# A change to a kernel

A Trainium2 kernel in Tile. Each change is traced through the code before it is run; then its result is given, and at the end why.

## The inputs

From the reference program:

~~~python
D_MODEL = 1024
BATCH = 1
SEQ = 512
DEPTH = 1
GRID_W = 64
CTX_LEN = 256
D_A = D_MODEL
HEAD_A = 64
H_A = D_A // HEAD_A
R_W = 64
R_A = 64
R_G = 128
SHIFT_W = 3
GN_EPS = 64e-5
D_B = D_MODEL
CHUNK = 128
G_B = 8
C_B = D_B // G_B
N_EXP = 16
CAP_FACTOR = 2
D_FF = 2 * D_MODEL
N_RWKV = 3 * D_A + 2 * R_W + 2 * R_A + R_G
N_IN = N_RWKV + 2 * D_B + 2 * D_MODEL
ALPHA = (2 * DEPTH) ** 0.25
BETA = (8 * DEPTH) ** -0.25
LN_EPS = 1e-5
kernel_name = "hybrid_rwkv7_gmlp_ecmoe_diffusion_block"
_first_inputs = setup_inputs
_narrow_inputs = setup_inputs
~~~

The reference program's inputs, by name, type and shape:

~~~text
x: float32 [1, 512, 1024]
c: float32 [1, 1024]
ctx: float32 [1, 256, 1024]
c_ctx: float32 [1024]
ada_w: float32 [1, 1024, 6144]
ada_b: float32 [1, 6144]
w_in: float32 [1, 1024, 7552]
shift_conv: float32 [1, 3, 3456]
w0: float32 [1, 2, 1024]
w2: float32 [1, 2, 64, 1024]
a0: float32 [1, 2, 1024]
a2: float32 [1, 2, 64, 1024]
g2: float32 [1, 128, 1024]
k_k: float32 [1, 1024]
k_a: float32 [1, 1024]
r_k: float32 [1, 16, 64]
lnx_g: float32 [1, 1024]
lnx_b: float32 [1, 1024]
sgu_ln_g: float32 [1, 1024]
sgu_ln_b: float32 [1, 1024]
sgu_w: float32 [1, 8, 128, 128]
sgu_b: float32 [1, 8, 128]
w_branch_a: float32 [1, 1024, 1024]
w_branch_b: float32 [1, 1024, 1024]
w_out: float32 [1, 1024, 1024]
ln1_g: float32 [1, 1024]
ln1_b: float32 [1, 1024]
router_w: float32 [1, 1024, 16]
exp_w1: float32 [1, 16, 1024, 2048]
exp_w3: float32 [1, 16, 1024, 2048]
exp_w2: float32 [1, 16, 2048, 1024]
ln2_g: float32 [1, 1024]
ln2_b: float32 [1, 1024]
~~~

## The kernel

This version passes the check below. Parts that the changes do not touch are left out, as marked.

~~~python
from contextlib import ExitStack
import concourse.bass as bass
import concourse.tile as tile
from concourse import mybir
from concourse._compat import with_exitstack
F32 = mybir.dt.float32
F32R = mybir.dt.float32r
I32 = mybir.dt.int32
AF = mybir.ActivationFunctionType
OP = mybir.AluOpType
AX = mybir.AxisListType
PSUM = bass.MemoryType.PSUM
DRAM = bass.MemoryType.DRAM
D = 1024
KT = 8
TL = 512
TC = 256
TT = TL + TC
C = 64
NCX = TC // C
NCL = TL // C
NC = NCX + NCL
NE = 16
FF = 2048
ALPHA = 2.0 ** 0.25
LN_EPS = 1e-5
GN_EPS = 64e-5
DEC = float(__import__("math").exp(-0.5))
BUFS = {"w": 3, "s": 11, "k4": 33}
PC = {}
_n = 0
for _k, _w in (("w0", 16), ("a0", 16), ("k_k", 8), ("k_a", 8), ("lnx_g", 8), ("lnx_b", 8), ("r_k", 8),
               ("shift", 81), ("ada_b", 16)):
    PC[_k] = _n
    _n += _w
NPC = _n
ROWS = ["sgu_ln_g", "sgu_ln_b", "sgu_b", "ln1_g", "ln1_b", "ln2_g", "ln2_b"]
@with_exitstack
def block_kernel(es: ExitStack, tc, x, ctx, cT, ada_w, ada_b, pc, rows, w_ch, w_vs, w2, a2, g2, sgu_w,
                 wba, wbb, w_out, rw, e1, e3, e2, out):
    nc = tc.nc
    V, S, G, PE, SY = nc.vector, nc.scalar, nc.gpsimd, nc.tensor, nc.sync
    cp = es.enter_context(tc.tile_pool(name="const", bufs=1))
    sm = es.enter_context(tc.tile_pool(name="small", bufs=2))
    big = es.enter_context(tc.tile_pool(name="big", bufs=1))
    pp = es.enter_context(tc.tile_pool(name="ps", bufs=8, space=PSUM))
    dp = es.enter_context(tc.tile_pool(name="dr", bufs=1, space=DRAM))
    es.enter_context(tc.manual_schedule())
    cnt = [0]
    def nm(p):
        cnt[0] += 1
        return f"{p}{cnt[0]}"
    def T(shape, name="t", dt=F32, tag="k4"):
        return big.tile(shape, dt, name=nm(name), tag=tag, bufs=BUFS[tag])
    def P(name="p"):
        return pp.tile([128, 512], F32, name=nm(name), tag="ps")
    def mm(o, l, r, start=True, stop=True):
        PE.matmul(o, l, r, start=start, stop=stop, skip_group_check=True)
    def mm3(o, l, r, start, stop):
        mm(o, l[0], r[0], start, False)
        mm(o, l[0], r[1], False, False)
        mm(o, l[1], r[0], False, stop)
    cTt = cp.tile([128, KT, 2], F32, name="cTt")
    SY.dma_start(cTt, cT)
    pcol = cp.tile([128, NPC], F32, name="pcol")
    SY.dma_start(pcol, pc)
    def col(name, i):
        j = PC[name] + i
        return pcol[:, j:j + 1]
    jp = T([128, 128], "jp", I32)
    G.iota(jp, pattern=[[1, 128]], base=0, channel_multiplier=-1)
    ident = cp.tile([128, 128], F32, name="ident")
    V.tensor_scalar(ident, jp, 0.0, None, op0=OP.is_equal)
    bones = cp.tile([128, 128], F32, name="bones")
    V.memset(bones, 0.0)
    V.memset(bones[0:64, 0:64], 1.0)
    V.memset(bones[64:128, 64:128], 1.0)
    jd = T([128, 64], "jd", I32)
    js = T([128, 64], "js", I32)
# ... lines 80 to 82 left out
    mS = cp.tile([128, 64], F32, name="mS")
    mF = cp.tile([128, 64], F32, name="mF")
    mR = cp.tile([128, 64], F32, name="mR")
    V.tensor_scalar(mS, jd, 0.0, None, op0=OP.is_gt)
    V.tensor_scalar(mF, jd, 0.0, None, op0=OP.is_ge)
    V.tensor_scalar(mR, js, 63.0, None, op0=OP.is_lt)
    rmask = T([128, TT], "rmask")
    G.memset(rmask, 1.0)
    G.memset(rmask[:, ::C], 0.0)
    iotas = cp.tile([128, 64], F32, name="iotas")
    G.iota(iotas, pattern=[[1, 64]], base=0, channel_multiplier=0, allow_small_or_imprecise_dtypes=True)
    omka = cp.tile([128, KT], F32, name="omka")
    V.tensor_scalar(omka, pcol[:, PC["k_a"]:PC["k_a"] + 8], -1.0, 1.0, op0=OP.mult, op1=OP.add)
    gC = cp.tile([128, 2, NC, KT], F32, name="gC")
    def rstd(v, n, eps):
        a = sm.tile([128, n], F32, name=nm("rv"), tag=f"rv{n}")
        y = sm.tile([128, n], F32, name=nm("ry"), tag=f"ry{n}")
        t = sm.tile([128, n], F32, name=nm("rt"), tag=f"rt{n}")
        V.tensor_scalar(a, v, eps, None, op0=OP.add)
        S.activation(t, a, AF.Sqrt)
        V.reciprocal(y, t)
        V.tensor_mul(t, y, y)
        V.tensor_mul(t, t, a)
        V.tensor_scalar(t, t, -0.5, 1.5, op0=OP.mult, op1=OP.add)
        V.tensor_mul(y, y, t)
        return y
    def ln_stats(xt, mv):
        st = sm.tile([128, 2, 6], F32, name=nm("st"), tag="st")
        for h in range(2):
            V.bn_stats(st[:, h, :], xt[:, h * 512:h * 512 + 512])
        V.bn_aggr(mv, st)
    def split(t, shape, eng=None):
        h = T(shape, "H", F32R)
        l = T(shape, "L", F32R)
        S.activation(h, t, AF.Copy)
        (eng or G).tensor_tensor(l, t, h.bitcast(F32), OP.subtract)
        return h, l
    class WStream:
        def __init__(self, srcs, ahead=3, pre=1, eng=None):
            self.srcs, self.ahead, self.pre, self.eng = srcs, ahead, pre, eng
            self.raw, self.hl, self.plain = {}, {}, ()
            self.nl = self.ns = 0
        def load_to(self, n):
            while self.nl < min(n, len(self.srcs)):
                t = T([128, 1024], "w", tag="w")
                SY.dma_start(t, self.srcs[self.nl])
                self.raw[self.nl] = t
                self.nl += 1
        def split_to(self, n):
            while self.ns < min(n, len(self.srcs)):
                self.load_to(self.ns + 1)
                if self.ns not in self.plain:
                    self.hl[self.ns] = split(self.raw.pop(self.ns), [128, 1024], self.eng)
                self.ns += 1
        def get(self, n):
            self.load_to(n + 1 + self.ahead)
            self.split_to(n + 1 + self.pre)
            return self.hl.pop(n)
        def take(self, n):
            self.load_to(n + 1 + self.ahead)
            return self.raw.pop(n)
    sP = cp.tile([128, KT, 32], F32, name="sP")
    V.memset(sP, 0.0)
    S.activation(sP[:, :, 0:2], cTt, AF.Silu)
    md = cp.tile([128, 2, KT, 2], F32, name="md")
    adab_col = pcol[:, PC["ada_b"]:PC["ada_b"] + 16].rearrange("p (a b) -> p a b", a=2)
    xts = []
    mv6 = cp.tile([128, 6, 2], F32, name="mv6")
    for i in range(6):
        xt = T([128, D], "x")
        SY.dma_start(xt, ctx[i * 128:(i + 1) * 128, :] if i < 2 else x[(i - 2) * 128:(i - 1) * 128, :])
        xts.append(xt)
    def ada_load(n, tag="k4"):
        ws = []
        for q in range(4):
            w = T([128, 2, 512], "adaw", tag=tag)
            SY.dma_start(w, ada_w[:, 2 * q:2 * q + 2, n * 512:(n + 1) * 512])
            ws.append(w)
        return ws
    def ada_chunk(ws):
        p = P("ada")
        for k in range(KT):
            g = k % 4
            mm(p[32 * g:32 * g + 32, :], sP[:, k, :], ws[k // 2][:, k % 2, :], start=(k < 4), stop=(k >= 4))
        a = T([128, 512], "adao")
        S.activation(a, p, AF.Copy)
        return a
    aw = [ada_load(n) for n in range(4)]
    for i in range(6):
        ln_stats(xts[i], mv6[:, i, :])
    r6 = rstd(mv6[:, :, 1], 6, LN_EPS)
    for i in range(6):
        V.tensor_scalar(xts[i], xts[i], mv6[:, i, 0:1], r6[:, i:i + 1], op0=OP.subtract, op1=OP.mult)
    for n in range(4):
        a = ada_chunk(aw[n])
        p = P("adt")
        for b in range(4):
            PE.transpose(p[:, b * 128:b * 128 + 128], a[:, b * 128:b * 128 + 128], ident)
        which, b0 = divmod(n * 4, 8)
        dst = md[:, which, b0:b0 + 4, :]
        V.tensor_reduce(dst, p.rearrange("p (b g m) -> p b m g", b=4, g=4)[:, :, 0:2, :], AX.X, OP.add)
        V.tensor_tensor(dst, dst, adab_col[:, which, b0:b0 + 4, None].to_broadcast([128, 4, 2]), OP.add)
        if which == 1:
            V.tensor_scalar(dst, dst, 1.0, None, op0=OP.add)
    zorder = [24, 25, 26]
    for ct in range(KT):
        zorder += [8 + ct, 16 + ct, ct]
    zorder += [27 + g for g in range(8)]
    wsrc = [w_ch[t].rearrange("p k n -> p (k n)") for t in zorder]
    ZV = 27
    wsrc[ZV:ZV] = [w_vs[n, :, 2 * q:2 * q + 2, :].rearrange("p a b -> p (a b)") for n in range(2) for q in range(4)]
    ZU = ZV + 8
    ZG = ZU + 8
    plain = set()
    for j in range(KT):
        wsrc += [t.rearrange("p k n -> p (k n)") for t in (w_ch[43 + j], wbb[j], w_ch[35 + j])]
        for k in range(4 * j, 4 * j + 4):
            plain.add(len(wsrc))
            wsrc.append(ada_w[:, k % 8, 2048 + (k // 8) * 1024:3072 + (k // 8) * 1024])
    zw = WStream(wsrc, ahead=2, pre=1)
    zw.plain = plain
    zw.load_to(3)
    w2p, a2p = [], []
    for d in range(2):
        for lst, src, nme in ((w2p, w2, "w2p"), (a2p, a2, "a2p")):
            t = T([128, D], nme)
            G.memset(t[64 - 64 * d:128 - 64 * d, :], 0.0)
            SY.dma_start(t[64 * d:64 * d + 64, :], src[d])
            lst.append(t)
    zw.split_to(1)
    hL = [[T([128, 2, TL], "hL", F32R, tag="s") for _ in range(4)] for _ in range(2)]
    hC = [[T([128, 4, TC], "hC", F32R) for _ in range(2)] for _ in range(2)]
    def hl(k):
        return hL[0][k // 2][:, k % 2, :], hL[1][k // 2][:, k % 2, :]
    def hc(k):
        return hC[0][k // 4][:, k % 4, :], hC[1][k // 4][:, k % 4, :]
    for k in range(KT):
        for (dst, i0, n, j) in ((hl(k), 2, 4, 0), (hc(k), 0, 2, 1)):
            p = P("ht")
            w = n * 128
            for i in range(n):
                PE.transpose(p[:, i * 128:i * 128 + 128], xts[i0 + i][:, k * 128:k * 128 + 128], ident)
            t = T([128, TL], "hf")
            V.tensor_scalar(t[:, :w], p[:, :w], md[:, 1, k, j:j + 1], md[:, 0, k, j:j + 1], op0=OP.mult, op1=OP.add)
            S.activation(dst[0], t[:, :w], AF.Copy)
            G.tensor_tensor(dst[1], t[:, :w], dst[0].bitcast(F32), OP.subtract)
    def zmm(w, want_ctx):
        wh, wl = (t.rearrange("p (k n) -> p k n", k=KT) for t in w)
        pl = P("zl")
        pc_ = P("zc") if want_ctx else None
        for k in range(KT):
            st, sp = k == 0, k == KT - 1
            hh, hlo = hl(k)
            mm(pl, wh[:, k, :], hh, st, False)
            mm(pl, wh[:, k, :], hlo, False, False)
            if want_ctx:
                ch_, cl = hc(k)
                mm(pc_[:, :TC], wh[:, k, :], ch_, st, False)
                mm(pc_[:, :TC], wh[:, k, :], cl, False, False)
                mm(pc_[:, :TC], wl[:, k, :], ch_, False, sp)
            mm(pl, wl[:, k, :], hh, False, sp)
        return pl, pc_
    def shifted(n, want_ctx, name):
        t = zorder[n]
        pl, pc_ = zmm(zw.get(n), want_ctx)
        o = T([128, TT if want_ctx else TL], name)
        w0c, w1c, w2c = (col("shift", i * 27 + t) for i in range(3))
        for (pz, off, n) in ((pc_, 0, TC), (pl, TC if want_ctx else 0, TL)):
            if pz is None:
                continue
            S.activation(o[:, off:off + n], pz[:, :n], AF.Identity, scale=w1c)
            V.scalar_tensor_tensor(o[:, off + 1:off + n], pz[:, 0:n - 1], w0c, o[:, off + 1:off + n],
                                   op0=OP.mult, op1=OP.add)
            V.scalar_tensor_tensor(o[:, off:off + n - 1], pz[:, 1:n], w2c, o[:, off:off + n - 1],
                                   op0=OP.mult, op1=OP.add)
        return o
    dwt = shifted(0, True, "dw")
    S.activation(dwt, dwt, AF.Tanh)
    dat = shifted(1, True, "da")
    sdg = cp.tile([128, TL], F32, name="sdg")
    dg = shifted(2, False, "dg")
    S.activation(sdg, dg, AF.Sigmoid)
    Ad_ = dp.tile([2, KT, 128, NC, C], F32, name="Ald")
    Rd_ = dp.tile([2, KT, 128, NCL, C], F32, name="Rhd")
    Xd_ = dp.tile([2, KT, 128, NC, 2, C], F32, name="Xkd")
    Vd = [dp.tile([TT, D], F32, name=f"Vd{d}") for d in range(2)]
    Bd = dp.tile([KT, 128, TL], F32, name="Bd")
    spills = []
    def flush():
        for a, b in spills:
            SY.dma_start(a, b)
        spills.clear()
    def ch(ap):
        return ap.rearrange("p (c n) -> p c n", n=C)
    def both(l, r):
        p1, p2 = P("b1"), P("b2")
        mm(p1, l, r[:, TC:TT])
        mm(p2[:, :TC], l, r[:, 0:TC])
        return ((p2[:, :TC], slice(0, TC)), (p1, slice(TC, TT)))
    st_ = {}
    def z_k(ct):
        s = st_[ct] = {}
        s["k"] = shifted(3 + 3 * ct, True, "kt")
        s["sq"] = T([128, TT], "sq")
        S.activation(s["sq"], s["k"], AF.Square, scale=col("k_k", ct))
    def z_v(ct):
        vt = st_[ct]["v"] = shifted(4 + 3 * ct, True, "vt")
        vr = st_[ct]["vr"] = T([128, TT], "vr")
        V.tensor_copy(vr.rearrange("p (a b) -> p a b", b=128), vt.rearrange("p (a b) -> p a b", b=128)[:, :, ::-1])
    def z_r(ct):
        st_[ct]["r"] = shifted(5 + 3 * ct, False, "rt")
    def prep_a(ct):
        s = st_[ct]
        cs = slice(ct * 128, ct * 128 + 128)
        for d in range(2):
            s["a", d] = T([128, TT], "a")
            s["g", d] = T([128, TT], "sg")
            for p, sl_ in both(a2p[d][:, cs], dat):
                S.activation(s["a", d][:, sl_], p, AF.Sigmoid, bias=col("a0", d * 8 + ct))
            for p, sl_ in both(w2p[d][:, cs], dwt):
                S.activation(s["g", d][:, sl_], p, AF.Sigmoid, bias=col("w0", d * 8 + ct))
        rs = s["sq"]
        pr = both(bones, rs)
        for p, sl_ in pr:
            V.tensor_scalar(rs[:, sl_], p, 1e-12, None, op0=OP.max)
        S.activation(rs, rs, AF.Ln)
        S.activation(rs, rs, AF.Exp, scale=-0.5)
        V.scalar_tensor_tensor(rs, s["k"], col("k_k", ct), rs, op0=OP.mult, op1=OP.mult)
        s["kk"] = rs
    def prep_v(ct):
        s = st_[ct]
        cs = slice(ct * 128, ct * 128 + 128)
        for d, src in enumerate((s["v"], s.pop("vr"))):
            vs = T([128, 6, 128], "vs")
            for lo, n in ((0, 4), (4, 2)):
                p = P("vT")
                for i in range(n):
                    t0 = (lo + i) * 128
                    PE.transpose(p[:, i * 128:i * 128 + 128], src[:, t0:t0 + 128], ident)
                S.activation(vs[:, lo:lo + n, :], p[:, :n * 128].rearrange("p (a b) -> p a b", a=n), AF.Copy)
            spills.append((Vd[d][:, cs].rearrange("(a p) n -> p a n", p=128), vs))
    def prep_b(ct, d):
        s = st_[ct]
        kt, rt, kk, a, sg = s["k"], s["r"], s["kk"], s["a", d], s["g", d]
        def rv(ap):
            return ap[:, ::-1] if d else ap
        kd = T([128, TT], "kd")
        V.tensor_scalar(kd, a, col("k_a", ct), omka[:, ct:ct + 1], op0=OP.mult, op1=OP.add)
        V.tensor_mul(kd, kd, kt)
        G.tensor_mul(a, a, kk)
        L = T([128, TT], "L")
        V.tensor_tensor_scan(L, rmask, rv(sg), 0.0, OP.mult, OP.add)
        Ge = T([128, NC, C + 1], "Ge")
        G.memset(Ge[:, :, 0:1], 1.0)
        S.activation(Ge[:, :, 1:], ch(L), AF.Exp, scale=-DEC)
        S.activation(L, L, AF.Exp, scale=DEC)
        V.tensor_copy(gC[:, d, :, ct], Ge[:, :, C])
        if d == 0:
            rk = T([128, TL], "rk")
            V.scalar_tensor_tensor(rk, rt, col("r_k", ct), kd[:, TC:], op0=OP.mult, op1=OP.mult)
            s["rk"] = rk
        ro = T([128, NCL, C], "ro")
        if d == 0:
            G.tensor_mul(ro, Ge[:, NCX:, 1:], ch(rt))
        else:
            G.tensor_mul(ro, Ge[:, 0:NCL, 0:C][:, ::-1, ::-1], ch(rt))
        V.tensor_mul(sg, L, rv(kd))
        V.tensor_mul(L, L, rv(a))
        al = T([128, NC, C], "al")
        V.tensor_mul(al, Ge[:, :, 0:C], ch(rv(kk)) if d == 0 else ch(kk)[:, ::-1, ::-1])
        spills.append((Ad_[d, ct], al))
        spills.append((Rd_[d, ct], ro))
        for e in range(2):
            h = slice(e * 64, e * 64 + 64)
            spills.append((Xd_[d, ct, h, :, e, :], ch(L)[h]))
            spills.append((Xd_[d, ct, h, :, 1 - e, :], ch(sg)[h]))
    def prep_bonus(ct):
        s = st_[ct]
        pb = P("bon")
        mm(pb, bones, s["rk"])
        bo = T([128, TL], "bo")
        V.tensor_mul(bo, pb, s["v"][:, TC:])
        spills.append((Bd[ct], bo))
    vg = []
    def z_vs(n, i):
        if i == 0:
            st_["ws"] = [zw.get(ZV + 4 * n + q) for q in range(4)]
        if n == 0:
            vg.append(T([128, D], "vg"))
        p = P("zv")
        for k in range(KT):
            hh, hlo = (t[:, i * 128:i * 128 + 128] for t in hl(k))
            wh, wl = (t.rearrange("p (a b) -> p a b", a=2)[:, k % 2, :] for t in st_["ws"][k // 2])
            mm3(p, (hh, hlo), (wh, wl), k == 0, k == KT - 1)
        S.activation(vg[i][:, n * 512:n * 512 + 512], p, AF.Gelu)
    for ct in range(KT):
        z_k(ct)
        if ct > 0:
            prep_a(ct - 1)
            prep_v(ct - 1)
        z_v(ct)
        if ct > 0:
            prep_b(ct - 1, 0)
        z_r(ct)
        if ct > 0:
            prep_bonus(ct - 1)
            prep_b(ct - 1, 1)
            st_.pop(ct - 1)
        flush() if ct > 1 else None
    prep_a(KT - 1)
    prep_v(KT - 1)
    for i in range(4):
        z_vs(0, i)
    prep_b(KT - 1, 0)
    prep_bonus(KT - 1)
    prep_b(KT - 1, 1)
    st_.pop(KT - 1)
    zw.eng = V
    for i in range(4):
        z_vs(1, i)
    flush()
    st_.pop("ws")
    steps = [(0, s) for s in range(NCX)] + [(1, s) for s in range(NCL)]
    nst = len(steps)
    def cidx(si, d):
        lat, s = steps[si]
        n = NCL if lat else NCX
        return lat, (n - 1 - s if d else s)
    def uidx(si, d):
        lat, c = cidx(si, d)
        c += NCX if lat else 0
        return NC - 1 - c if d else c
    Asd = dp.tile([nst // 2, 2, 2, 2, 2, KT, 32, 32], F32, name="Asd")
    Xsd = dp.tile([nst // 2, 2, 2, 2, 2, KT, 32, 32], F32, name="Xsd")
    Xpd = dp.tile([nst // 2, 2, 2, 2, KT, 32, 32], F32, name="Xpd")
    tmpi = [cp.tile([128, 256], F32, name=f"tmpi{i}") for i in range(2)]
    AL, XX, AP_, TP, X1, BK, RO, UV, SV = {}, {}, {}, {}, {}, {}, {}, {}, {}
    def halves(e):
        return (slice(0, 64), slice(64, 128)) if e == 0 else (slice(64, 128), slice(0, 64))
    def prep_load(si):
        for d in range(2):
            u = uidx(si, d)
            al = T([128, 2, KT, C], "al")
            xx = T([128, KT, 2, C], "xx")
            for e in range(2):
                own, oth = halves(e)
                G.memset(al[oth, e], 0.0)
                SY.dma_start(al[own, e], Ad_[d, :, own, u, :].rearrange("c p n -> p c n"))
            SY.dma_start(xx.rearrange("p c s n -> p c (s n)"),
                         Xd_[d, :, :, u].rearrange("c p s n -> p c (s n)"))
            AL[si, d], XX[si, d] = al, xx
    def prep(si, d):
# ... lines 435 to 438 left out
        for b in range(2):
# ... lines 440 to 444 left out
            for e in range(2):
                own, oth = halves(e)
                S.activation(ap[own, cc, :], p[own, :, e, :], AF.Copy)
                V.tensor_tensor(al[oth, e, cc, :], p[oth, :, e, :],
                                mS[oth, None, :].to_broadcast([64, 4, C]), OP.mult)
    def wave_out(si):
        w, s = divmod(si, 2)
        av = AP_[si].rearrange("p d c i -> p (d c) i")
        for e in range(2):
            for h in range(2):
                r0 = e * 64 + h * 32
                SY.dma_start(Asd[w, h, s, e].rearrange("d c j i -> j (d c) i"), av[r0:r0 + 32, :, h * 32:h * 32 + 32])
    RS = 6
    inv = {"gen": None}
    def pump(n):
        while n > 0 and inv["gen"] is not None:
            if next(inv["gen"], None) is None:
                inv["gen"] = None
            n -= 1
    def rank1(eng, Dt, X, tm, r0, j, m):
        n = 31 - j
        tv = tm[:, :m * n].rearrange("p (m i) -> p m i", m=m)
        eng.tensor_tensor(tv, Dt[:, j, None, j + 1:].to_broadcast([128, m, n]),
                          X[:, 0:m, j:j + 1].to_broadcast([128, m, n]), OP.mult)
        eng.tensor_tensor(X[:, 0:m, j + 1:], X[:, 0:m, j + 1:], tv, OP.subtract)
    def wave(w):
        Dt = T([128, 32, 32], "Dt")
        SY.dma_start(Dt, Asd[w].rearrange("h s e d c j i -> (h s e d c) j i"))
        X = T([128, 32, 32], "Xt")
        xa, xb = X[:, :RS], X[:, RS:]
        G.memset(X, 0.0)
        G.memset(X.rearrange("p a b -> p (a b)")[:, ::33], 1.0)
        for j in range(RS, 31):
            rank1(G, Dt, xb, tmpi[1], RS, j, j + 1 - RS)
        def gen():
            for j in range(31):
                rank1(V, Dt, xa, tmpi[0], 0, j, min(j + 1, RS))
                yield 1
        inv["gen"] = gen()
        inv["t"] = (w, Dt, X)
    def wave_done():
        pump(99)
        w, Dt, X = inv.pop("t")
        V.tensor_copy(Dt[0:64], X[0:64].rearrange("p m i -> p i m"))
        SY.dma_start(Xsd[w].rearrange("h s e d c m i -> (h s e d c) m i"), X)
        SY.dma_start(Xpd[w].rearrange("s e d c m i -> (s e d c) m i"), Dt[0:64])
    st_tp = {}
    def wave_in(si):
        w, s = divmod(si, 2)
        tp, x1 = st_tp["tp", si % 4], st_tp["x1", si % 2]
        TP[si], X1[si] = tp, x1
        tv = tp.rearrange("p d c i -> p (d c) i")
        for e in range(2):
            for h in range(2):
                r0 = e * 64 + h * 32
                SY.dma_start(tv[r0:r0 + 32, :, h * 32:h * 32 + 32], Xsd[w, h, s, e].rearrange("d c m i -> m (d c) i"))
            SY.dma_start(x1[e * 64:e * 64 + 32, e].rearrange("p d c i -> p (d c) i"),
                         Xpd[w, s, e].rearrange("d c m i -> m (d c) i"))
    def statics():
        for i in range(4):
            st_tp["tp", i] = T([128, 2, KT, C], "tp", tag="s")
            G.memset(st_tp["tp", i], 0.0)
        for i in range(2):
            st_tp["x1", i] = T([128, 2, 2, KT, 32], "x1", tag="s")
            G.memset(st_tp["x1", i], 0.0)
        st_tp["o1"] = T([128, 2, 2, KT, 32], "o1", tag="s")
        G.memset(st_tp["o1"], 0.0)
        for d in range(2):
            st_tp["zn", d] = T([128, 2, KT, C], "zn", tag="s")
            G.memset(st_tp["zn", d], 0.0)
    def row(i, tag="k4"):
        t = T([128, D], "row", tag=tag)
        SY.dma_start(t, rows[i:i + 1, :].to_broadcast([128, D]))
        return t
    sg_g, sg_b, sb_r = row(0), row(1), row(2)
    swt = T([128, 8, 128], "swt")
    SY.dma_start(swt, sgu_w)
    mv4 = cp.tile([128, 4, 2], F32, name="mv4")
    for i in range(4):
        ln_stats(vg[i], mv4[:, i, :])
    r4 = rstd(mv4[:, :, 1], 4, LN_EPS)
    for i in range(4):
        V.tensor_scalar(vg[i], vg[i], mv4[:, i, 0:1], r4[:, i:i + 1], op0=OP.subtract, op1=OP.mult)
        V.tensor_mul(vg[i], vg[i], sg_g)
        V.tensor_add(vg[i], vg[i], sg_b)
    ysH = [T([128, 2, TL], "ysH", F32R) for _ in range(4)]
    ysL = [T([128, 2, TL], "ysL", F32R) for _ in range(4)]
    ug = {}
    def u_z(g):
        pl, _ = zmm(zw.get(ZU + g), False)
        ug[g] = T([128, TL], "u")
        S.activation(ug[g], pl, AF.Gelu)
    def u_s(g):
        p = P("sgu")
        for i in range(4):
            mm(p[:, i * 128:i * 128 + 128], vg[i][:, g * 128:g * 128 + 128], swt[:, g, :])
        t = T([128, 4, 128], "sgt")
        V.tensor_tensor(t, p.rearrange("p (a b) -> p a b", a=4),
                        sb_r[:, None, g * 128:g * 128 + 128].to_broadcast([128, 4, 128]), OP.add)
        u = ug.pop(g)
        V.tensor_mul(u, t.rearrange("p a b -> p (a b)"), u)
        H, L = ysH[g // 2][:, g % 2, :], ysL[g // 2][:, g % 2, :]
        S.activation(H, u, AF.Copy)
        G.tensor_tensor(L, u, H.bitcast(F32), OP.subtract)
    for g in range(9):
        if g < 8:
            u_z(g)
        if g > 0:
            u_s(g - 1)
    Md = dp.tile([KT, 128, TL], F32, name="Md")
    Gd = dp.tile([KT, 128, TL], F32, name="Gd")
    Mo = dp.tile([4, 128, D], F32, name="Mo")
    adb = T([128, D], "adb")
    G.memset(adb, 0.0)
    ones = T([128, 128], "ones")
    G.memset(ones, 1.0)
    late = {}
    def ada_part(k, w):
        wi, k = divmod(k, 8)
        if k == 0:
            SY.dma_start(adb[0:1, :], ada_b[2 * wi:2 * wi + 2, :].rearrange("a n -> (a n)")[None, :])
            late["a"] = T([128, D], "adacc")
        a = late["a"]
        V.scalar_tensor_tensor(a, w, sP[:, k, 0:1], adb if k == 0 else a, op0=OP.mult, op1=OP.add)
    def ada_row(wi):
        a = late.pop("a")
        m = T([128, D], "mod")
        for h in range(2):
            hs = slice(h * 512, h * 512 + 512)
            p = P("adr")
            mm(p, ones, a[:, hs])
            S.activation(m[:, hs], p, AF.Identity, bias=1.0 if wi == 2 else 0.0)
        spills.append((Mo[wi], m))
    prep_load(0)
    prep_load(1)
    for j in range(KT):
        z0 = ZG + 7 * j
        pl, _ = zmm(zw.get(z0), False)
        gs = T([128, TL], "gs")
        S.activation(gs, pl, AF.Sigmoid)
        wh, wl = (t.rearrange("p (k n) -> p k n", k=KT) for t in zw.get(z0 + 1))
        p = P("bb")
        for k in range(KT):
            mm3(p, (wh[:, k, :], wl[:, k, :]), (ysH[k // 2][:, k % 2, :], ysL[k // 2][:, k % 2, :]), k == 0, k == KT - 1)
        V.tensor_mul(gs, gs, p)
        pl, _ = zmm(zw.get(z0 + 2), False)
        ga = T([128, TL], "ga")
        S.activation(ga, pl, AF.Sigmoid)
        flush()
        for k in range(4):
            ada_part(4 * j + k, zw.take(z0 + 3 + k))
        spills.append((Md[j], gs))
        spills.append((Gd[j], ga))
        if j == 1:
            for s in range(2):
                for d in range(2):
                    prep(s, d)
        if j == 2:
            wave_out(0)
            wave_out(1)
            wave(0)
        if j > 3:
            pump(8)
        if j % 2:
            ada_row(j // 2)
    flush()
    statics()
    wave_done()
    wave_in(0)
    wave_in(1)
    def level(si):
        ap, tp, x1, o1 = AP_.pop(si), TP[si], X1.pop(si), st_tp["o1"]
        for d in range(2):
            p = P("l1")
            pv = p[:, :256].rearrange("p (c n) -> p c n", n=32)
            for e in range(2):
                r0 = e * 64 + 32
                for ct in range(KT):
                    mm(pv[r0:r0 + 32, ct], ap[:, d, ct, 32:64], x1[:, e, d, ct, :])
            for e in range(2):
# ... lines 625 to 635 left out
    def vload(dst, si, d):
        lat, c = cidx(si, d)
        t0 = (TC if lat else 0) + (c ^ d) * C
        src = Vd[d][t0:t0 + C, :].rearrange("t (c e n) -> t c e n", c=KT, e=2)
        SY.dma_start(dst[64:128, 0], src[:, :, 0, :])
        SY.dma_start(dst[0:64, 1], src[:, :, 1, :])
    def sv_load(si):
        for d in range(2):
            SV[si, d] = T([128, 2, KT, C], "sv")
            vload(SV[si, d], si, d)
    def uv_load(si):
        for d in range(2):
            lat, c = cidx(si, d)
            UV[si, d] = T([128, 2, KT, C], "uv")
            vload(UV[si, d], si, d)
            if lat:
                ro = RO[si, d] = T([128, 2, KT, C], "ro")
                for e in range(2):
                    own, oth = halves(e)
                    G.memset(ro[oth, e], 0.0)
                    SY.dma_start(ro[own, e], Rd_[d, :, own, c, :].rearrange("c p n -> p c n"))
    def keys_t(si):
        for d in range(2):
            bk = BK[si, d] = T([128, KT, 2, C], "bk")
            xx = XX[si, d]
            for b in range(2):
                p = P("bk")
                for q in range(4):
                    PE.transpose(p[:, q * 128:q * 128 + 128], xx[:, 4 * b + q].rearrange("p s n -> p (s n)"), ident)
                S.activation(bk[:, 4 * b:4 * b + 4], p.rearrange("p (c e n) -> p c e n", c=4, e=2), AF.Copy)
    yt = [None] * 4
    QS = {}
    def zed(si, d):
        al, sv, zn = AL.pop((si, d)), SV[si, d], st_tp["zn", d]
        zp = P("zp").rearrange("p (c n) -> p c n", c=KT)
        for e in range(2):
            for ct in range(KT):
                mm(zp[halves(e)[0], ct], al[:, e, ct, :], sv[:, e, ct, :])
        S.activation(zn[0:64, 0], zp[0:64], AF.Copy, scale=-1.0)
        S.activation(zn[64:128, 1], zp[64:128], AF.Copy, scale=-1.0)
    def you(si, d):
        tp, uv, zn = TP[si][:, d], UV[si, d], st_tp["zn", d]
        up = P("up").rearrange("p (c n) -> p c n", c=KT)
        for e in range(2):
            for ct in range(KT):
                mm(up[halves(e)[0], ct], tp[:, ct, :], zn[:, e, ct, :])
        S.activation(uv[0:64, 0], up[0:64], AF.Copy)
        S.activation(uv[64:128, 1], up[64:128], AF.Copy)
    def state(si, d):
        bk, sv, uv, svn = BK.pop((si, d)), SV[si, d], UV[si, d], SV[si + 1, d]
        u = uidx(si, d)
        sp = P("sp").rearrange("p (c n) -> p c n", c=KT)
        for e in range(2):
            for ct in range(KT):
                mm(sp[halves(e)[0], ct], bk[:, ct, e, :], uv[:, e, ct, :])
        for e in range(2):
            own, _ = halves(e)
            V.tensor_tensor(svn[own, e], sp[own], sv[own, e], OP.add)
            V.tensor_tensor(svn[own, e], svn[own, e], gC[own, d, u, :, None].to_broadcast([64, KT, C]), OP.mult)
    def query(si, d):
        xx, ro = XX.pop((si, d)), RO[si, d]
        qs = QS[si, d] = T([128, 2, KT, C], "qs", tag="w")
        mq = mR if d else mF
        for b in range(2):
            p = P("qs").rearrange("p (c e n) -> p e c n", c=4, e=2)
            for q in range(4):
                ct = 4 * b + q
                mm(p[:, :, q], xx[:, ct].rearrange("p s n -> p (s n)"), ro[:, :, ct, :])
            for e in range(2):
                V.tensor_tensor(qs[:, e, 4 * b:4 * b + 4, :], p[:, e], mq[:, None, :].to_broadcast([128, 4, C]), OP.mult)
    def why(si, d):
        lat, c = cidx(si, d)
# ... lines 708 to 783 left out
    YA, MG = {}, {}
    HALF = ((1, 2), (0, 3))
    def gnorm(i):
        yv = yt[i].rearrange("p (h n) -> p h n", n=64)
        mu = sm.tile([128, 16], F32, name=nm("gm"), tag="gm")
        vr = sm.tile([128, 16], F32, name=nm("gv"), tag="gv")
        V.tensor_reduce(mu, yv, AX.X, OP.add)
        V.tensor_scalar(mu, mu, 1.0 / 64, None, op0=OP.mult)
        V.tensor_tensor(yv, yv, mu[:, :, None].to_broadcast([128, 16, 64]), OP.subtract)
        sq = T([128, 16, 64], "gsq")
        S.activation(sq, yv, AF.Square)
        V.tensor_reduce(vr, sq, AX.X, OP.add)
        V.tensor_scalar(vr, vr, 1.0 / 64, None, op0=OP.mult)
        rg = rstd(vr, 16, GN_EPS)
        V.tensor_tensor(yv, yv, rg[:, :, None].to_broadcast([128, 16, 64]), OP.mult)
    def readout(half):
        H = [T([128, 4, 256], "yAH", F32R) for _ in range(2)]
        L = [T([128, 4, 256], "yAL", F32R) for _ in range(2)]
        YA[half] = (H, L)
        for o, i in enumerate(HALF[half]):
            bo = T([128, KT, 128], "bo")
            SY.dma_start(bo, Bd[:, :, i * 128:i * 128 + 128].rearrange("c p n -> p c n"))
            for b in range(2):
                p = P("yT").rearrange("p (a n) -> p a n", a=4)
                pg = P("gg").rearrange("p (a n) -> p a n", a=4)
                t = T([128, 4, 128], "yf")
                for q in range(4):
                    ct = 4 * b + q
                    PE.transpose(p[:, q, :], yt[i][:, ct * 128:ct * 128 + 128], ident)
                    mm(pg[:, q, :], st_tp["g2"][:, ct * 128:ct * 128 + 128], sdg[:, i * 128:i * 128 + 128])
                for q in range(4):
                    ct = 4 * b + q
                    S.activation(t[:, q, :], p[:, q, :], AF.Identity, scale=col("lnx_g", ct), bias=col("lnx_b", ct))
                V.tensor_add(t, t, bo[:, 4 * b:4 * b + 4, :])
                V.tensor_mul(t, t, pg)
                hd, ld = H[b][:, :, o * 128:o * 128 + 128], L[b][:, :, o * 128:o * 128 + 128]
                S.activation(hd, t, AF.Copy)
                V.tensor_tensor(ld, t, hd.bitcast(F32), OP.subtract)
    def branch_a(half):
        H, L = YA.pop(half)
        gb = []
        for src in (Gd, Md):
            for b in range(2):
                t = T([128, 4, 256], "gb")
                for o, i in enumerate(HALF[half]):
                    SY.dma_start(t[:, :, o * 128:o * 128 + 128],
                                 src[4 * b:4 * b + 4, :, i * 128:i * 128 + 128].rearrange("c p n -> p c n"))
                gb.append(t)
        aws = WStream([wba[j].rearrange("p k n -> p (k n)") for j in range(KT)], ahead=2, pre=1)
        mH = [T([128, 4, 256], "mgH", F32R) for _ in range(2)]
        mL = [T([128, 4, 256], "mgL", F32R) for _ in range(2)]
        MG[half] = (mH, mL)
        for j in range(KT):
            wh, wl = (t.rearrange("p (k n) -> p k n", k=KT) for t in aws.get(j))
            p = P("ba")[:, :256]
            for k in range(KT):
                mm3(p, (wh[:, k, :], wl[:, k, :]), (H[k // 4][:, k % 4, :], L[k // 4][:, k % 4, :]), k == 0, k == KT - 1)
            t = T([128, 256], "mt")
            V.tensor_mul(t, gb[j // 4][:, j % 4, :], p)
            V.tensor_add(t, t, gb[2 + j // 4][:, j % 4, :])
            hd = mH[j // 4][:, j % 4, :]
            S.activation(hd, t, AF.Copy)
            V.tensor_tensor(mL[j // 4][:, j % 4, :], t, hd.bitcast(F32), OP.subtract)
    x1t, h2t = {}, {}
    aff = cp.tile([128, 4, NE], F32, name="aff")
    def norm(t, g, b, eg, eb):
        mv = sm.tile([128, 2], F32, name=nm("mv"), tag="mv")
        ln_stats(t, mv)
        r = rstd(mv[:, 1:2], 1, LN_EPS)
        return mv, r
    def out_proj(half):
        mH, mL = MG.pop(half)
        R = st_tp
        for o, i in enumerate(HALF[half]):
            xr_ = T([128, D], "xr")
            SY.dma_start(xr_, x[i * 128:(i + 1) * 128, :])
            t = T([128, D], "x1")
            for n in range(2):
                ns = slice(n * 512, n * 512 + 512)
                p = P("yx")
                for k in range(KT):
                    l = tuple(m[k // 4][:, k % 4, o * 128:o * 128 + 128] for m in (mH, mL))
                    wh, wl = R["wo"][k]
                    mm3(p, l, (wh[:, ns], wl[:, ns]), k == 0, k == KT - 1)
                V.tensor_mul(t[:, ns], p, R["gt1"][:, ns])
            V.scalar_tensor_tensor(t, xr_, ALPHA, t, op0=OP.mult, op1=OP.add)
            mv, r = norm(t, None, None, None, None)
            V.tensor_scalar(t, t, mv[:, 0:1], r, op0=OP.subtract, op1=OP.mult)
            V.tensor_mul(t, t, R["l1g"])
            V.tensor_add(t, t, R["l1b"])
            x1t[i] = t
            h = T([128, D], "h2")
            mv, r = norm(t, None, None, None, None)
            V.tensor_scalar(h, t, mv[:, 0:1], r, op0=OP.subtract, op1=OP.mult)
            V.tensor_mul(h, h, R["sc2"])
            V.tensor_add(h, h, R["sh2"])
            h2t[i] = h
    def router(i):
# ... lines 882 to 891 left out
        mx = sm.tile([128, 1], F32, name=nm("mx"), tag="mx")
        V.tensor_reduce(mx, p[:, :NE], AX.X, OP.max, negate=True)
        sme = sm.tile([128, 1], F32, name=nm("sme"), tag="sme")
        S.activation(aff[:, i, :], p[:, :NE], AF.Exp, bias=mx, accum_out=sme)
        V.reciprocal(sme, sme)
        V.tensor_scalar(aff[:, i, :], aff[:, i, :], sme, None, op0=OP.mult)
        p = P("aT")
        PE.transpose(p[:NE, :128], aff[:, i, :], ident)
        V.tensor_copy(st_tp["affT"][:, i * 128:i * 128 + 128], p[:NE, :128])
    for si in range(nst):
        run_step(si)
        if si == nst - 3:
            st_tp["g2"] = T([128, D], "g2", tag="s")
            SY.dma_start(st_tp["g2"], g2)
            for i in HALF[0]:
                gnorm(i)
        if si == nst - 2:
            readout(0)
    for i in HALF[1]:
        gnorm(i)
    branch_a(0)
    wos = WStream([w_out[k * 128:(k + 1) * 128, :] for k in range(KT)])
    wos.load_to(3)
    readout(1)
    st_tp["wo"] = [wos.get(k) for k in range(KT)]
    st_tp["gt1"] = T([128, D], "gt1", tag="s")
    SY.dma_start(st_tp["gt1"], Mo[0])
    st_tp["l1g"], st_tp["l1b"] = row(3, "s"), row(4, "s")
    st_tp["sh2"] = T([128, D], "sh2", tag="s")
    SY.dma_start(st_tp["sh2"], Mo[1])
    st_tp["sc2"] = T([128, D], "sc2", tag="s")
    SY.dma_start(st_tp["sc2"], Mo[2])
    st_tp["rw"] = T([128, KT, NE], "rw", tag="s")
    SY.dma_start(st_tp["rw"], rw)
    affT = st_tp["affT"] = T([NE, TL], "affT", tag="s")
    out_proj(0)
    branch_a(1)
    for i in HALF[0]:
# ... lines 930 to 934 left out
    m8 = cp.tile([NE, 8], F32, name="m8")
    V.tensor_copy(wk, affT)
    for _ in range(8):
# ... lines 938 to 941 left out
    V.tensor_scalar(wk, wk, 0.0, None, op0=OP.is_lt)
    slot = T([NE, TL], "slot")
    V.tensor_tensor_scan(slot, on16, wk, 0.0, OP.mult, OP.add)
    V.tensor_mul(slot, slot, wk)
    V.tensor_scalar(slot, slot, -1.0, None, op0=OP.add)
    sl = cp.tile([128, 4, NE], F32, name="sl")
    oh, og = [], []
    for i in range(4):
# ... lines 950 to 953 left out
        V.tensor_tensor(o, iotas[:, None, :].to_broadcast([128, NE, 64]),
                        sl[:, i, :, None].to_broadcast([128, NE, 64]), OP.is_equal)
        oh.append(o)
    for i in range(4):
        o2 = T([128, NE, 64], "og")
        G.tensor_tensor(o2, oh[i], aff[:, i, :, None].to_broadcast([128, NE, 64]), OP.mult)
        og.append(o2)
    xe = {}
    def gather(e0):
        t = T([128, KT, 128], "xe", tag="s")
        for b in range(2):
            p = P("xe")
            for q in range(4):
                k = 4 * b + q
                for i in range(4):
                    mm(p[:, q * 128:q * 128 + 128], h2t[i][:, k * 128:k * 128 + 128],
                       oh[i][:, e0:e0 + 2, :].rearrange("p e s -> p (e s)"), start=(i == 0), stop=(i == 3))
            S.activation(t[:, 4 * b:4 * b + 4, :], p.rearrange("p (a b) -> p a b", a=4), AF.Copy)
        for j in range(2):
            xe[e0 + j] = t[:, :, j * 64:j * 64 + 64]
    acc = [T([128, D], "acc") for _ in range(4)]
    gather(0)
    for e in range(NE):
        if e % 2 == 1 and e + 1 < NE:
            gather(e + 1)
        X = xe[e]
# ... lines 980 to 987 left out
        for hf in range(2):
            pn = [P("hh") for _ in range(2)]
            for k in range(KT):
# ... lines 991 to 994 left out
                for n in range(2):
                    ns = slice(n * 512, n * 512 + 512)
                    mm(pn[n][0:64], X[:, k, :], wa[:, ns], start=(k == 0), stop=(k == KT - 1))
                    mm(pn[n][64:128], X[:, k, :], wb[:, ns], start=(k == 0), stop=(k == KT - 1))
            for n in range(2):
                hd = T([64, 2, 512], "hd", tag="s")
                S.activation(hd[:, 0, :], pn[n][0:64], AF.Silu)
                V.tensor_tensor(hd[:, 1, :], hd[:, 0, :], pn[n][64:128], OP.mult)
                p = P("hT")
                for q in range(4):
# ... lines 1005 to 1007 left out
        py = P("ye")
# ... lines 1009 to 1032 left out
        V.scalar_tensor_tensor(acc[i], x1t[i], ALPHA, acc[i], op0=OP.mult, op1=OP.add)
# ... lines 1034 to 1041 left out
    def pcols(a):
        return np.ascontiguousarray(a).reshape(-1, 128).T
    def blocks(w):
        k, n = w.shape
        return np.ascontiguousarray(w.reshape(k // 128, 128, n // 128, 128).transpose(2, 1, 0, 3))
    w_in = g["w_in"][0]
    nr = 3456
    w_ch = np.concatenate([w_in[:, :nr + 1024], w_in[:, nr + 2048:]], axis=1)
    w_vs = w_in[:, nr + 1024:nr + 2048]
    ada_w = g["ada_w"][0]
    ada_b = g["ada_b"][0]
# ... lines 1053 to 1079 left out
def kernel(**inputs):
# ... lines 1081 to 1085 left out
    for name, a in _layout(inputs).items():
        a = np.ascontiguousarray(a)
        arrays[f"in_{name}"] = a
        args.append(nc.dram_tensor(f"in_{name}", a.shape, mybir.dt.from_np(a.dtype), kind="ExternalInput").ap())
    o = nc.dram_tensor("out_0_dram", (512, 1024), F32, kind="ExternalOutput").ap()
# ... lines 1091 to 1095 left out
~~~

## The check

Each version is built for the chip and then run in the instruction-level simulator with its race detector on. The run must end, and the outputs must be finite and agree with the reference within bounds. A version can fail by a data race, a semaphore race, a deadlock, NaN or inf, wrong values, a read of memory that it has not written, or a refusal by the build. The simulator fills memory that was never written with NaN and refuses most reads of bytes that still belong to an earlier tile. Tile gives a tile its slot at its first write; tiles of one tag take their slots in the order in which the code first writes them, while other ready work may be reordered; a deadlock over slots is found when the kernel is built. The race detector takes semaphore waits and drains, with what follows from them, as order. Queue order serves between TensorE's matmuls and transposes, except in the row-tile case below; on another engine it does not order a compute instruction's write after an earlier compute instruction's read, whatever the distance. It also counts as data races, when nothing orders them, two engines on one PSUM bank and 32-partition quadrant, reads included; two matmuls from different row tiles of one tiling mode into one bank and quadrant; and two Pool instructions in which different Q7 cores both read or both write the same 16 partitions, the cores being counted from each operand's start partition. A wait on an engine's compute instruction covers its earlier compute instructions. Most reads of SBUF or PSUM bytes last written under another tensor's name are refused, padding included.

## Change 1, to the kernel above

~~~diff
--- before.py
+++ after.py
@@ -26,7 +26,7 @@
 LN_EPS = 1e-5
 GN_EPS = 64e-5
 DEC = float(__import__("math").exp(-0.5))
-BUFS = {"w": 3, "s": 11, "k4": 33}
+BUFS = {"w": 3, "s": 11, "k4": 35}
 PC = {}
 _n = 0
 for _k, _w in (("w0", 16), ("a0", 16), ("k_k", 8), ("k_a", 8), ("lnx_g", 8), ("lnx_b", 8), ("r_k", 8),
@@ -118,9 +118,9 @@
         (eng or G).tensor_tensor(l, t, h.bitcast(F32), OP.subtract)
         return h, l
     class WStream:
-        def __init__(self, srcs, ahead=3, pre=1, eng=None):
+        def __init__(self, srcs, ahead=3, pre=1, eng=None, plain=None):
             self.srcs, self.ahead, self.pre, self.eng = srcs, ahead, pre, eng
-            self.raw, self.hl, self.plain = {}, {}, ()
+            self.raw, self.hl, self.plain = {}, {}, plain or {}
             self.nl = self.ns = 0
         def load_to(self, n):
             while self.nl < min(n, len(self.srcs)):
@@ -128,19 +128,22 @@
                 SY.dma_start(t, self.srcs[self.nl])
                 self.raw[self.nl] = t
                 self.nl += 1
-        def split_to(self, n):
-            while self.ns < min(n, len(self.srcs)):
-                self.load_to(self.ns + 1)
-                if self.ns not in self.plain:
-                    self.hl[self.ns] = split(self.raw.pop(self.ns), [128, 1024], self.eng)
-                self.ns += 1
+        def step(self):
+            n = self.ns
+            self.load_to(n + 1 + self.ahead)
+            t = self.raw.pop(n)
+            if n in self.plain:
+                self.plain[n](t)
+            else:
+                self.hl[n] = split(t, [128, 1024], self.eng)
+            self.ns += 1
         def get(self, n):
-            self.load_to(n + 1 + self.ahead)
-            self.split_to(n + 1 + self.pre)
+            while self.ns <= n:
+                self.step()
+            want = self.pre
+            while self.ns < len(self.srcs) and len(self.hl) < 1 + want:
+                self.step()
             return self.hl.pop(n)
-        def take(self, n):
-            self.load_to(n + 1 + self.ahead)
-            return self.raw.pop(n)
     sP = cp.tile([128, KT, 32], F32, name="sP")
     V.memset(sP, 0.0)
     S.activation(sP[:, :, 0:2], cTt, AF.Silu)
@@ -193,14 +196,15 @@
     wsrc[ZV:ZV] = [w_vs[n, :, 2 * q:2 * q + 2, :].rearrange("p a b -> p (a b)") for n in range(2) for q in range(4)]
     ZU = ZV + 8
     ZG = ZU + 8
-    plain = set()
+    plain, late = {}, {"row": [], "wi": 0}
     for j in range(KT):
-        wsrc += [t.rearrange("p k n -> p (k n)") for t in (w_ch[43 + j], wbb[j], w_ch[35 + j])]
-        for k in range(4 * j, 4 * j + 4):
-            plain.add(len(wsrc))
-            wsrc.append(ada_w[:, k % 8, 2048 + (k // 8) * 1024:3072 + (k // 8) * 1024])
-    zw = WStream(wsrc, ahead=2, pre=1)
-    zw.plain = plain
+        for q, t in enumerate((w_ch[43 + j], wbb[j], w_ch[35 + j])):
+            wsrc.append(t.rearrange("p k n -> p (k n)"))
+            for k in range(4 * j + (0, 1, 3)[q], 4 * j + (1, 3, 4)[q]):
+                plain[len(wsrc)] = lambda w, k=k: ada_part(k, w)
+                wsrc.append(ada_w[:, k % 8, 2048 + (k // 8) * 1024:3072 + (k // 8) * 1024])
+    ZG1, ZG2, ZGN = 2, 5, 7
+    zw = WStream(wsrc, ahead=2, pre=2, plain=plain)
     zw.load_to(3)
     w2p, a2p = [], []
     for d in range(2):
@@ -209,7 +213,7 @@
             G.memset(t[64 - 64 * d:128 - 64 * d, :], 0.0)
             SY.dma_start(t[64 * d:64 * d + 64, :], src[d])
             lst.append(t)
-    zw.split_to(1)
+    zw.step()
     hL = [[T([128, 2, TL], "hL", F32R, tag="s") for _ in range(4)] for _ in range(2)]
     hC = [[T([128, 4, TC], "hC", F32R) for _ in range(2)] for _ in range(2)]
     def hl(k):
@@ -297,10 +301,15 @@
         for d in range(2):
             s["a", d] = T([128, TT], "a")
             s["g", d] = T([128, TT], "sg")
-            for p, sl_ in both(a2p[d][:, cs], dat):
-                S.activation(s["a", d][:, sl_], p, AF.Sigmoid, bias=col("a0", d * 8 + ct))
-            for p, sl_ in both(w2p[d][:, cs], dwt):
-                S.activation(s["g", d][:, sl_], p, AF.Sigmoid, bias=col("w0", d * 8 + ct))
+        for o, lst, src, bias in (("a", a2p, dat, "a0"), ("g", w2p, dwt, "w0")):
+            for d in range(2):
+                p = P("b1")
+                mm(p, lst[d][:, cs], src[:, TC:])
+                S.activation(s[o, d][:, TC:], p, AF.Sigmoid, bias=col(bias, d * 8 + ct))
+            p = P("b2")
+            for d in range(2):
+                mm(p[:, d * TC:d * TC + TC], lst[d][:, cs], src[:, :TC])
+                S.activation(s[o, d][:, :TC], p[:, d * TC:d * TC + TC], AF.Sigmoid, bias=col(bias, d * 8 + ct))
         rs = s["sq"]
         pr = both(bones, rs)
         for p, sl_ in pr:
@@ -377,6 +386,9 @@
         S.activation(vg[i][:, n * 512:n * 512 + 512], p, AF.Gelu)
     for ct in range(KT):
         z_k(ct)
+        if ct > 1:
+            prep_bonus(ct - 2)
+            st_.pop(ct - 2)
         if ct > 0:
             prep_a(ct - 1)
             prep_v(ct - 1)
@@ -385,10 +397,10 @@
             prep_b(ct - 1, 0)
         z_r(ct)
         if ct > 0:
-            prep_bonus(ct - 1)
             prep_b(ct - 1, 1)
-            st_.pop(ct - 1)
         flush() if ct > 1 else None
+    prep_bonus(KT - 2)
+    st_.pop(KT - 2)
     prep_a(KT - 1)
     prep_v(KT - 1)
     for i in range(4):
@@ -397,7 +409,6 @@
     prep_bonus(KT - 1)
     prep_b(KT - 1, 1)
     st_.pop(KT - 1)
-    zw.eng = V
     for i in range(4):
         z_vs(1, i)
     flush()
@@ -516,6 +527,20 @@
         t = T([128, D], "row", tag=tag)
         SY.dma_start(t, rows[i:i + 1, :].to_broadcast([128, D]))
         return t
+    Mo = dp.tile([4, 128, D], F32, name="Mo")
+    adb = T([128, D], "adb")
+    G.memset(adb, 0.0)
+    ones = T([128, 128], "ones")
+    G.memset(ones, 1.0)
+    def ada_part(k, w):
+        wi, k = divmod(k, 8)
+        if k == 0:
+            SY.dma_start(adb[0:1, :], ada_b[2 * wi:2 * wi + 2, :].rearrange("a n -> (a n)")[None, :])
+            late["a"] = T([128, D], "adacc")
+        a = late["a"]
+        V.scalar_tensor_tensor(a, w, sP[:, k, 0:1], adb if k == 0 else a, op0=OP.mult, op1=OP.add)
+        if k == 7:
+            late["row"].append(a)
     sg_g, sg_b, sb_r = row(0), row(1), row(2)
     swt = T([128, 8, 128], "swt")
     SY.dma_start(swt, sgu_w)
@@ -553,21 +578,8 @@
             u_s(g - 1)
     Md = dp.tile([KT, 128, TL], F32, name="Md")
     Gd = dp.tile([KT, 128, TL], F32, name="Gd")
-    Mo = dp.tile([4, 128, D], F32, name="Mo")
-    adb = T([128, D], "adb")
-    G.memset(adb, 0.0)
-    ones = T([128, 128], "ones")
-    G.memset(ones, 1.0)
-    late = {}
-    def ada_part(k, w):
-        wi, k = divmod(k, 8)
-        if k == 0:
-            SY.dma_start(adb[0:1, :], ada_b[2 * wi:2 * wi + 2, :].rearrange("a n -> (a n)")[None, :])
-            late["a"] = T([128, D], "adacc")
-        a = late["a"]
-        V.scalar_tensor_tensor(a, w, sP[:, k, 0:1], adb if k == 0 else a, op0=OP.mult, op1=OP.add)
     def ada_row(wi):
-        a = late.pop("a")
+        a = late["row"].pop(0)
         m = T([128, D], "mod")
         for h in range(2):
             hs = slice(h * 512, h * 512 + 512)
@@ -578,21 +590,20 @@
     prep_load(0)
     prep_load(1)
     for j in range(KT):
-        z0 = ZG + 7 * j
+        z0 = ZG + ZGN * j
+        zw.eng = V
         pl, _ = zmm(zw.get(z0), False)
         gs = T([128, TL], "gs")
         S.activation(gs, pl, AF.Sigmoid)
-        wh, wl = (t.rearrange("p (k n) -> p k n", k=KT) for t in zw.get(z0 + 1))
+        wh, wl = (t.rearrange("p (k n) -> p k n", k=KT) for t in zw.get(z0 + ZG1))
         p = P("bb")
         for k in range(KT):
             mm3(p, (wh[:, k, :], wl[:, k, :]), (ysH[k // 2][:, k % 2, :], ysL[k // 2][:, k % 2, :]), k == 0, k == KT - 1)
         V.tensor_mul(gs, gs, p)
-        pl, _ = zmm(zw.get(z0 + 2), False)
+        pl, _ = zmm(zw.get(z0 + ZG2), False)
         ga = T([128, TL], "ga")
         S.activation(ga, pl, AF.Sigmoid)
         flush()
-        for k in range(4):
-            ada_part(4 * j + k, zw.take(z0 + 3 + k))
         spills.append((Md[j], gs))
         spills.append((Gd[j], ga))
         if j == 1:
@@ -605,8 +616,9 @@
             wave(0)
         if j > 3:
             pump(8)
-        if j % 2:
-            ada_row(j // 2)
+        if late["row"]:
+            ada_row(late["wi"])
+            late["wi"] += 1
     flush()
     statics()
     wave_done()
@@ -911,7 +923,7 @@
         gnorm(i)
     branch_a(0)
     wos = WStream([w_out[k * 128:(k + 1) * 128, :] for k in range(KT)])
-    wos.load_to(3)
+    wos.step()
     readout(1)
     st_tp["wo"] = [wos.get(k) for k in range(KT)]
     st_tp["gt1"] = T([128, D], "gt1", tag="s")
~~~

### Trace

1. The diff, hunk by hunk.
 - `BUFS["k4"]` goes from 33 to 35 slots.
 - `WStream` takes `plain` as a dict of callbacks. `split_to` and `take` go, `step` comes, and `get` now fills `hl` to `1 + pre`.
 - `wsrc` interleaves ada slices between the gate weights, with `ZG1, ZG2, ZGN = 2, 5, 7`, and `zw` gets `pre=2`.
 - `zw.split_to(1)` becomes `zw.step()`.
 - `prep_a` puts both directions' context columns in one bank, `b2`.
 - `prep_bonus` and `st_.pop` move one iteration later.
 - `zw.eng = V` moves from before `z_vs(1, i)` to the gate loop.
 - `Mo`, `adb`, `ones` and `ada_part` move before the row loads. Finished accumulators queue in `late["row"]`, and `ada_row` pops from there.
 - `wos.load_to(3)` becomes `wos.step()`.

2. Space. The largest k4, s and w tiles are 4096 B: [128,1024], [128,2,8,64] and [128,2,512] fp32. So 35 + 11 + 3 = 49 slots take 200704 B.
 Const tiles, rounded to 32 B: cTt 64, pcol (169 columns) 704, ident and bones 1024, masks 768, iotas 256, omka 32, gC 768, sP 1024, md 128, mv6 64, sdg 2048, tmpi 2048, mv4 32, aff 256, m8 32, sl 256. Sum 9504.
 Small pool at two buffers: rv/ry/rt 192 + 192 + 384 + 192, st 128, gm and gv 256, mv/mx/sme 192. Sum 1536.
 Total 211744 B. The Trainium skill's SBUF page gives about 208 KiB usable, so about 1,100 B remain. Left-out lines could hold another const tile. The printed sum fits.

3. `w` slots (3). Start: `zw.load_to(3)` loads 0, 1, 2. `step` with n=0 calls `load_to(3)`, which adds nothing, then splits 0. Next, n=1 calls `load_to(4)`: item 3 takes the slot of item 0, whose readers (ACT copy, Pool subtract) are already written. For a plain item the reader is `scalar_tensor_tensor` in `ada_part`, written before the next load. No wait points forward.

4. Which items does `get` reach, and is `ada_part` bound by then? `ZV`=27, `ZU`=35, `ZG`=43. `z_vs(1,0)` gets up to 34 and fills to 36. `u_z(6)` asks 41 and ends with 41, 42, 43. `u_z(7)` asks 42, then steps plain 44 (k=0) and 45. `ada_part`, `adb` and the memset of `adb` come before `row(0)`, hence before `u_z(7)`. `late` exists since `wsrc`, and `k=k` pins each lambda's index. Bound in time.

5. Index layout. For each j: offset 0 w_ch[43+j], 1 ada 4j, 2 wbb, 3 and 4 ada 4j+1 and 4j+2, 5 w_ch[35+j], 6 ada 4j+3. The asks `z0`, `z0+2`, `z0+5` match. `plain[len(wsrc)]` is taken after the `ZV` insertion, so the keys are final.

6. Are the ada rows finished when popped? At j the ask for z0+5 steps plain z0+6, pair z0+7, plain z0+8, pair z0+9. Parts through 4j+4 are done.
 j=0: 0..4, no row. j=1: 0..8, part 7 appends row 0, and part 8 opens a new `adacc` without touching the old tile. j=3 has part 15, j=5 part 23. j=7: the list ends at z0+6, part 31, so row 3 is appended.
 `late["wi"]` runs 0, 1, 2, 3 and the `wi == 2` bias still falls on the third. Part 8 rewrites `adb[0:1, :]` after part 0's read; both are accesses of one tile, so the framework adds the wait. The flush after the loop stores the last row. Values are unchanged.

7. Does `pre=2` plus late bonus overfill k4? Fixed in the z loop: rmask 1, w2p/a2p 4, hC 4, dwt and dat 2, making 11. Two prefetched pairs add 4.
 In `prep_b(ct-1, 0)`: k, kk, v, r, a×2, g×2 of ct-1 are 8; k, sq, v, vr of ct are 4; kd, L, Ge, rk, ro, al are 6. That is 33 of 35.
 In `prep_b(ct-1, 1)`: 11 + 4 + 7 (k, kk, v, r, a, g, rk) + 5 + 5 = 32.

8. Step 7 leaves out tiles waiting in `spills`. At ct=2 the ct=0 spills (vs 2, al 2, ro 2, L 2, sg 2) are unflushed and the plain sum passes 35. Is that a cycle? The same sum before the change is 11 + 2 + 11 + 5 + 2 + 4 = 35 against 33 slots already at `prep_a(1)`, and grows after it, yet that kernel builds. The stores depend only on finished data and need no k4 slot, so they are ready work that can be taken early and free their tiles. What counts is tiles whose last reader needs a later slot, and that is the 33 of step 7, against 31 of 33 before.

9. Bonus one iteration late: `v` and `rk` of ct-2 stay until after `z_k(ct)`. There: 11 + 6 (three pairs) + v, rk 2 + five of ct-1 = 24, then kt, sq, bo. It fits. Coverage: iterations 2..7 do 0..5, then `prep_bonus(KT - 2)` does 6 and the later call 7. Each `st_.pop` follows its bonus. `v` is never rewritten. All of `Bd` is written.

10. `z_vs`: four held pairs and two ahead are 12 tiles, plus rmask 1, ct=7's k, kk, v, r, a×2, g×2 (8), and up to 4 vg, giving 25. Then `prep_b` adds 6, 31 at most. Gate loop at j=5: ys 8, adb and ones 2, adacc 2, AL/XX 8, AP about 2 (`prep` is partly left out), Dt and X 2, pairs 6, gs, ga, mod 3. That is 33. Both fit.

11. `prep_a` bank sharing. `mm(p[:, d * TC:d * TC + TC], ...)` for d=1 writes the bank that ACT reads for d=0. The Trainium skill's PSUM page calls a TensorE write beside an ACT read of one bank and quadrant a collision even at disjoint columns. Both go through one PSUM tile `p`, and the framework's bank tracker serializes same-bank accesses of two engines within a tensor, so the second matmul waits for the first activation. Its start flag clears bits only, per that page, and the d=0 group is a single finished matmul. Destinations are as before: `TC:` from b1, `:TC` from b2. Every column of a and g is written before `prep_b` reads it.

12. Splits on Pool through the u phase: operands `t`, `h.bitcast(F32)`, `l` are SBUF, so they are legal. V takes over at j=0.

13. `wos.step()` has ahead=3: `load_to(4)` asks a fourth w slot before split 0. Load 3 waits on split 0, which waits only on load 0 and two k4 slots. Before the change, `get(0)` also called `load_to(4)` ahead of the split. k4 then: yt 2, MG 4, pair 2, YA 4, bo, yf, about 14. No cycle. `get(0)` next finds one pair and steps n=1. `branch_a` uses `pre=1`, with the same depth as before.

14. Left-out lines might still call `take` or `split_to`, or hold a const tile over about 1,100 B; nothing printed shows it. The riskiest new access is the d=1 matmul into `b2` beside ACT's read, closed by the tracker in step 11; next is slot pressure, 33 of 35 in step 7. No fault was found, so the forecast is a pass.

Verdict before the run: it passes the check (chance of passing: 79 in 100).

### Result

The version deadlocked.

~~~text
DeadlockException: Deadlock detected!
Tile w228_1237 (needed by I-1238, InstDMACopy from kernel.py::128) is waiting for a slot of tag 'w' of pool 'big' (bufs=3); all of that tag's slots are held by w178_975, w188_1027, w215_1153.
Tile sg198_1097 (needed by I-1113, InstActivation from kernel.py::308) is waiting for a slot of tag 'k4' of pool 'big' (bufs=35); all of that tag's slots are held by H179_977, H189_1029, L173_960, L180_978, L184_1014, L190_1030, a197_1096, a199_1098, a2p52_275, a2p54_281, al177_973, al187_1025, bo196_1094, da115_554, dw109_490, hC65_296, hC66_297, hC67_298, hC68_299, kt145_825, kt193_1083, rmask4_95, ro176_969, ro186_1021, rt182_1006, sg148_835, sg150_837, sq146_832, sq194_1090, vr171_954, vs159_869, vs162_880, vt170_947, w2p51_272, w2p53_278.
If the tiles on a line above must be live at the same time, raise bufs= for their tag or give some of them another tag.
  line 1103, in kernel: with tile.TileContext(nc) as tc:
~~~

## Trying a fix

At ct=2 `sg198` in `prep_a(1)` finds 35 `k4` slots held: fixed 11, pairs 4, ct=1's `k`, `sq`, `v`, `vr`, `r` 5, ct=2's `k`, `sq` 2, `a` 2, `bo196`, and ten ct=0 tiles in `spills`. Step 8 calls their stores ready, but `flush() if ct > 1 else None` skipped ct=1, so they are queued on SY after load `w228`. That load, in `z_r(2)`, needs `w178`'s slot. `step` splits `w178` only in `z_v(2)`, whose pair queues for `k4` behind `sg198`: a cycle. Before the change, `split_to` had split the corresponding item in `z_k(2)`. `step` with `pre=2` set it off. The ct=0 stores must precede ct=2's loads; flushing at ct=1 supplies that and keeps the new stream. The `z_vs` and gate sums fit with their spills.

~~~diff
--- before.py
+++ after.py
@@ -399,5 +399,5 @@
         if ct > 0:
             prep_b(ct - 1, 1)
-        flush() if ct > 1 else None
+        flush()
     prep_bonus(KT - 2)
     st_.pop(KT - 2)
~~~

The ten stores now precede ct=2's loads on SY. Until `z_v` splits, an iteration holds at most 30 of 35: fixed 11, pairs 6, ct-1 eight, ct two, `vs` two, `bo`. Then the `z_r` load can go, and the stores behind it free tiles for `prep_b`. At ct=0 the list is empty. The gate loop reaches about 34, partly resting on left-out lines; that and about 1,100 B of spare space are the remaining risks. A pass is likely. Chance of passing: 80 in 100.

The patched version passed the check.

The run confirms the cause and the one-line patch: `flush()` at ct=1 cures the fault by queuing finished stores before ct=2's loads. The patched version was not run on a chip. It gives up the freedom of ct=2's three weight loads to go ahead of the ct=0 stores; only the last of them, `w228`, had to come behind those stores. The ten tiles make fourteen stores, since each `L` and each `sg` is stored in two halves. No line of change 1's stream, `pre=2` or bank sharing is taken back. The gate loop's 34 rests partly on left-out lines and was not measured. The printed code shows no other place to mend.

## Why change 1 failed

The deciding rule is that an engine's queue keeps the written order, so finished stores cannot pass a waiting load. It is read from `es.enter_context(tc.manual_schedule())`; the message fits it, but names only the two slot waits, and the link through the stores is derived. Before the change, each weight load ahead of the flush needed only a slot whose split lay before `prep_a`.

On a chip. The build stops while the instructions are being ordered, so no program exists and nothing reaches a chip.

The trace in hindsight. Step 8 failed. It formed the right sum, then dismissed it: "The stores depend only on finished data and need no k4 slot, so they are ready work that can be taken early". Until `flush()` runs no store instruction exists, and `SY.dma_start(a, b)` then follows `SY.dma_start(t, self.srcs[self.nl])` on the same queue. Its 35 against 33 was left as "yet that kernel builds", without the reason.

Step 3's "No wait points forward" holds for each w slot's own wait but not across tags. The w slot of an item that is split returns only after that split, which takes two k4 slots. With `pre=2`, `get(11)` loads item 15, needing item 12's slot, whose split is written in `get(10)`, after `prep_a(1)`. In the z loop `step` alone puts that split only one `get` before the load, whatever `pre` is, because it counts `ahead` from the item being split and not from the item asked for; `pre=2` adds the second held pair.

Step 7's 33 and 32, step 9's 24 and step 10's 25 and 31 count only part of what is held, since unflushed spill tiles are missing; in step 10 these include the two `vs` of ct=7 and the `bo` of ct=6. With `vs` and `bo`, step 7's 33 is 36, but `kd` and `a` are read for the last time before `al` is written, so `prep_b(ct-1, 0)` peaks at 35, at `ro`. In `prep_b(ct-1, 1)`, `vs`, `bo` and the four spilled tiles of d=0 make 34 held before `kd`, so the patched version still relies on the sync queue reaching its stores there; by then the `z_r` load waits on nothing later. Step 11's shared bank was not the fault, and the patched version keeps it unchanged.

Two smaller slips did not decide the result. In step 6 the ask for `z0+2`, not the one for `z0+5`, steps `z0+6` and `z0+7`; the parts done by the end of each j are as stated. In step 13 "the same depth as before" holds for the split pairs only: `get(j)` in `branch_a` now loads through item j+3, where it loaded through j+2.

To carry over. When a change moves a prefetch's loads, or the reads that free their slots, and the loads share an in-order queue with deferred stores, find which split frees each load's slot and whether it needs slots that those unflushed stores still hold. Count tiles waiting in the spill list as held until the loads written ahead of their flush on that queue can go.
